# A change to a kernel

A Trainium2 kernel in raw Bass. Each change is traced through the code before it is run; then its result is given, and at the end why.

## The inputs

From the reference program:

~~~python
D_MODEL = 1024
BATCH = 1
SEQ = 512
DEPTH = 1
GRID_W = 64
CTX_LEN = 256
NA_HEADS = 8
NA_HEAD_DIM = 64
NA_WIDTH = NA_HEADS * NA_HEAD_DIM
NA_KH = 8
NA_KW = 16
NA_QB_W = 16
NA_KB_W = NA_QB_W + NA_KW
NA_NCB = GRID_W // NA_QB_W
HG_HEADS = 4
HG_DK = 128
HG_WIDTH = HG_HEADS * HG_DK
HG_CHUNK = 64
MIX_WIDTH = NA_WIDTH + HG_WIDTH
IN_COLS = 3 * NA_WIDTH + 5 * HG_WIDTH
PEER_HEADS = 8
PEER_NKEYS = 128
PEER_EXPERTS = PEER_NKEYS * PEER_NKEYS
PEER_TOPK = 16
PEER_DQ = 256
PEER_BLOCK = 128
N_MOD = 6
EPS = 1e-6
DEPTH_2 = 2
BLOCK = 128
RET_HEADS = 4
RET_DIM = 128
SB_HEADS = 8
SB_DIM = 64
DIFF_HEADS = 8
DIFF_DIM = 64
REL_BUCKETS = 32
REL_MAX_DIST = 128
D_FF = 2816
CONV_W = 3
ALPHA = (2 * DEPTH_2) ** 0.25
BETA = (8 * DEPTH_2) ** -0.25
LN_EPS = 1e-5
ROPE_BASE = 10000.0
RET_W = RET_HEADS * RET_DIM
SB_W = SB_HEADS * SB_DIM
EVEN_IN = 4 * RET_W + 3 * SB_W
EVEN_SPLITS = [RET_W, 2 * RET_W, 3 * RET_W, 4 * RET_W, 4 * RET_W + SB_W, 4 * RET_W + 2 * SB_W]
def setup_inputs(seed=0):
    out = dict(first_inputs(seed))
    for name, value in second_inputs(seed + 1).items():
        if name != "x":
            out[name + "_2"] = value
    return out
def setup_inputs(seed=0):
    import zlib
    import numpy as np
    out = dict(_drawn_inputs(seed))
    spreads = {}
    factors = {'b_mod': 4.555,
     'norm1': 4.495,
     'norm2': 13.128,
     'na_rpb': 8.0,
     'hg_lb': 4.556,
     'hg_norm': 5.717,
     'lam_q1_2': 8.0,
     'lam_k1_2': 8.0,
     'lam_q2_2': 42.44,
     'lam_k2_2': 33.528,
     'subln_g_2': 27.516,
     'conv_b_2': 6.339}
    for name, (base, spread) in spreads.items():
        noise = np.random.default_rng([zlib.crc32(name.encode()), seed]).standard_normal(out[name].shape)
        drawn = base * np.exp(spread * noise) if base else spread * noise
        out[name] = jnp.asarray(drawn.astype(out[name].dtype))
    for name, factor in factors.items():
        out[name] = (out[name] * factor).astype(out[name].dtype)
    return out
~~~

## The kernel

This version passes the check below. Parts that the changes do not touch are left out, as marked.

~~~python
from contextlib import ExitStack
import concourse.bass as bass
import numpy as np
from concourse import mybir
F32 = mybir.dt.float32
F32R = mybir.dt.float32r
U32 = mybir.dt.uint32
U8 = mybir.dt.uint8
ALU = mybir.AluOpType
ACT = mybir.ActivationFunctionType
AX = mybir.AxisListType
P = 128
D = 1024
KT = D // P
S = 512
# ... lines 16 to 18 left out
NCB = GRID_W // QB
# ... lines 20 to 23 left out
PEER_HEADS, NKEYS, TOPK = 8, 128, 16
SLOTS = PEER_HEADS * TOPK
TT = S // P
RET_HEADS, SB_HEADS, DIFF_HEADS = 4, 8, 8
# ... lines 28 to 66 left out
NORM_FROM = {name: KT * j for j, name in enumerate(("h1", "hc", "h2", "x2", "x3", "x4", "x5", "out"))}
# ... lines 68 to 75 left out
def build(nc, t):
    ctx = ExitStack()
    place = {}
    with ctx:
# ... lines 80 to 88 left out
        def sem(name):
            return ctx.enter_context(nc.semaphore(name))
        RING = sb("RING", [P, NSLOT, BLK * P])
        RHI = sb("RHI", [P, NSLOT, BLK * P], F32R)
        XL, XC = sb("XL", [P, KT, S]), sb("XC", [P, KT, C])
        HL, HC = sb("HL", [P, KT, S]), sb("HC", [P, KT, C])
# ... lines 95 to 101 left out
        STAT = sb("STAT", [P, S])
# ... lines 103 to 105 left out
        PS = ctx.enter_context(nc.psum_tensor("PS", [P, 8 * 512], F32))
        PEER_UV = nc.dram_tensor("peer_uv", (NKEYS * NKEYS, 2 * D), F32, kind="Internal").ap()
        def bank(b, a=0, n=512):
            return PS[:, b * 512 + a:b * 512 + a + n]
        def ar(a, n):
            return AR[:, a:a + n]
# ... lines 112 to 114 left out
        s_in = sem("inputs_landed")
        w_landed = [sem(f"chunk_landed{j}") for j in range(NSLOT)]
        chunk_used = sem("chunk_used")
        phase = sem("phase_done")
        dve_step, act_step, pool_step = sem("vector_step"), sem("scalar_step"), sem("gpsimd_step")
        w_high, w_split = sem("chunk_high_parts"), sem("chunk_split")
        x_split = sem("activations_split")
        norm_out = sem("norm_out")
        s_out = sem("output_written")
        def barrier(eng, n):
            eng.drain().then_inc(phase, 1)
            eng.wait_ge(phase, 4 * n)
# ... lines 127 to 153 left out
        VW = ar(12288, 4096).rearrange("p (a b) -> p a b", a=4)
        VC = ar(16384, 1024).rearrange("p (a b) -> p a b", a=4)
        MIX = ar(23552, 4096).rearrange("p (a b) -> p a b", a=8)
        EW = ar(27648, 3072)
        SQ = ar(0, 6144)
        def parts_at(a, n=KT):
            return over("AR", F32R, [P, n, S], a)
# ... lines 161 to 164 left out
        FACTS = (parts_at(0, FT), parts_at(FT * S, FT))
        SB_CONST = over("AR", F32R, [P, 3, P])
        SBW = 1280
        SBS = [[over("AR", F32R, [P, SBW], 512 + SBW * (2 * j + x)) for x in range(2)] for j in range(2)]
        STRIPS = [[over(n, F32R, [P, 4, S], a) for n, a in x] for x in ((("XC", 0), ("HC", 0)),
                                                                        (("AR", 12288), ("AR", 14336)))]
        FULL = ar(FT * S, FT * S).rearrange("p (a b) -> p a b", a=FT)
        def rotary(eng, steps, src, dst, tmp):
            x1, x2 = (src.rearrange("p (n x) s -> p x n s", x=2)[:, x] for x in range(2))
            y1, y2 = (dst.rearrange("p (n x) s -> p x n s", x=2)[:, x] for x in range(2))
            cos, sin = (c.unsqueeze(1).to_broadcast([P, 2, S]) for c in (COS, SIN))
# ... lines 176 to 187 left out
        HLF, HCF, XCF = (x[:].rearrange("p k s -> p (k s)") for x in (HL, HC, XC))
        BT = EW.rearrange("p (h k m) -> p h k m", h=NA_HEADS, k=NA_KH)
        HM = HLF[:, 3072:3584].bitcast(U8)
        MROWS = [ar(8192, 512), EW[:, 2048:2560], STAT[:]]
# ... lines 192 to 195 left out
        NP_ = [HLF[:, 512 * j:512 * j + 512] for j in range(4)]
        NPT = [HLF[:, 2048 + 512 * j:2560 + 512 * j] for j in range(2)]
        NBM = [HCF[:, 256 * j:256 * j + 256] for j in range(4)]
        NA_STEPS = NA_HEADS // 2 * NCB
        HALVES = [slice(0, 64), slice(64, P)]
        NEGMAX, ROWSUM, ROWINV = (SMALL[:, 32 * j:32 * j + 32] for j in range(3))
        B = HLF[:, 0:3072]
        QE, AT, QK = [ar(0, 2048), ar(2048, 2048)], [ar(4096, 2048), ar(6144, 2048)], ar(8192, 2048)
        SS = [x.rearrange("p (h n v) -> p h n v", h=HG_HEADS, n=TT) for x in (XCF, HCF)]
# ... lines 205 to 220 left out
        IDX = XCF[:, 0:512].bitcast(U32)
        GATE, RAW, GA = XCF[:, 512:1024], XCF[:, 1024:1536], XCF[:, 1536:2048]
        ROWS_UV = [ar(4096 + 2 * D * j, 2 * D) for j in range(6)] + [
            RHI_F[:, 2 * j:2 * j + 2, :].rearrange("p a b -> p (a b)") for j in range(2)]
        WEIGHT = HCF[:, 1152:1664]
        NDIAG = 8
        DIAG = HCF[:, 128:128 + NDIAG * P].rearrange("p (a b) -> p a b", a=NDIAG)
        PO = HLF.rearrange("p (a b) -> p a b", a=TT)
        four = lambda a: ar(a, 2048).rearrange("p (a b) -> p a b", a=4)
        RQ, RK, RG, SBQ, SBK, RV, SV, RQR, RKR = (four(2048 * j) for j in range(9))
        COS, SIN = ar(18432, 512), ar(18944, 512)
        DECAY = four(19456)
        PAST, NPAST, NTRI, NONE = (ar(21504 + 128 * j, 128) for j in range(4))
        SDEC = NP_
# ... lines 235 to 241 stand in the diff
        DQH = over("AR", F32R, [P, KT, S], 24576)
        DKH = [over("AR", F32R, [P, S], 28672 + S * h)[:] for h in range(4)] + [
            over("HL", F32R, [P, S], 3072 + S * h)[:] for h in range(2)] + [
            over("AR", F32R, [P, S], 16384 + S * h)[:] for h in (6, 7)]
        DLATE = 6
        MIX3S = parts_at(16384), parts_at(20480)
        DO = eight(20480)
        DV = ar(8192, 4096).rearrange("p (a b) -> p a b", a=TT)
        DP = [[x[:, a + 512 * r:a + 512 * r + 512] for r in range(2)] for x, a in ((HLF, 0), (HLF, 1024), (AR, 16384))]
        DWT = [HLF[:, 2048 + 512 * j:2560 + 512 * j] for j in range(2)]
        DNM, DRS, DRI = SMALL[:, 0:64], SMALL[:, 64:128], SMALL[:, 128:192]
        LAMS, NLAM, SUBG = SMALL[:, 192:198], SMALL[:, 198:199], SMALL[:, 199:200]
        DSS = DROOT = SMALL[:, 200:232]
        DJUNK = [STAT[:, P * j:P * j + P] for j in range(TT)]
        DBY_POOL = 7
        s_bt, s_hm, masks_ready = sem("bias_table_landed"), sem("level_masks_landed"), sem("level_masks_ready")
        s_keys, s_even, s_strip = sem("keys_landed"), sem("even_tables_landed"), sem("strips_landed")
        cs_ready, mod_ready = sem("silu_c_ready"), sem("modulation_ready")
        rows_clear, mod_rows, mod_turned = sem("modulation_rows_clear"), sem("modulation_rows"), sem("modulation_turned")
        ctx_sq, ctx_sum, ctx_root, ctx_scaled = sem("ctx_sq"), sem("ctx_sum"), sem("ctx_root"), sem("ctx_scaled")
        n1 = {"use": 0, **{k: sem(f"n1_{k}") for k in ("sq", "sum", "root", "scaled")}}
        rms_sems = {k: sem(f"rms_{k}") for k in ("res", "sq", "sum", "root", "scaled")}
        n2, nf = ({"use": j, **rms_sems} for j in range(2))
        ln_sems = {k: sem(f"ln_{k}") for k in ("res", "sq", "sum", "root", "scaled", "mean", "dev")}
        ln = [{"use": j, **ln_sems} for j in range(4)]
        def after(eng, s, key, n, per):
            eng.wait_ge(s[key], s["use"] * per + n)
        v_turned, eye_ready = sem("v_turned"), sem("eye_ready")
        proj = [sem(f"proj{j}_evacuated") for j in range(3)]
        na = {k: sem(f"na_{k}") for k in ("bias", "s", "max", "exp", "p", "t", "pt", "av", "o", "inv")}
        lb_ready = sem("lower_bound_ready")
        hg_sems = {k: sem(f"hg_{k}") for k in ("f", "lf", "ready", "qe", "at", "d", "e", "qk", "a", "p", "kd", "kt",
                                               "kz", "u")}
        hg = [{"use": d, **hg_sems} for d in range(2)]
        ho = {k: sem(f"ho_{k}") for k in ("o", "sq", "sum", "root")}
        wq_evac, ht_full, ht_evac = sem("wq_evacuated"), sem("ht_full"), sem("ht_evacuated")
        pk_s, pk_sc, pk_top, pk_exp, pk_idx = (sem(f"pk_{k}") for k in ("s", "sc", "top", "exp", "idx"))
        uv_copied, uv_copied_late = sem("peer_uv_copied"), sem("peer_uv_copied_late")
        row_landed = [sem(f"row_landed{j}") for j in range(NROW)]
        row_used, dotted = sem("rows_used"), sem("rows_dotted")
# ... lines 282 to 287 stand in the diff
        up_sems = {k: sem(f"up_{k}") for k in ("c", "half", "evac", "sg", "full", "high", "act", "down")}
        up = [{"use": l, **up_sems} for l in range(2)]
        df = {k: sem(f"df_{k}") for k in ("lam", "lams", "lame", "late", "s", "max", "exp", "w", "t", "wt", "av", "o",
                                          "squares", "root", "scaled", "scaled_last", "turned")}
        dv_evac = sem("dv_evacuated")
        def copy_rows(eng, i, done):
            rows, x = slice(COPY_ROWS * (i // 2), COPY_ROWS * (i // 2 + 1)), i % 2
            eng.dma_start(PEER_UV[rows, D * x:D * x + D], t[("peer_u", "peer_v")[x]][rows]).then_inc(done, 16)
        nc_block = ctx.enter_context(nc.Block())
        @nc_block.sync
        def _(sp):
            sp.dma_start(XL[:], t["xl"]).then_inc(s_in, 16)
            sp.dma_start(PAR[:], t["par"]).then_inc(s_in, 16)
            sp.dma_start(XC[:], t["xc"]).then_inc(s_in, 16)
# ... lines 302 to 317 left out
        def _(pool):
# ... lines 319 to 323 left out
            pool.dma_start(XCF, t["level_masks"]).then_inc(s_hm, 16)
            pool.wait_ge(s_bt, 16)
            for i in range(2 * NA_STEPS):
                pair, b = divmod(i // 2, NCB)
                h = 2 * pair + i % 2
# ... lines 329 to 337 left out
            pool.tensor_copy(HM, XCF).then_inc(masks_ready, 1)
            pool.memset(MROWS[2], 0.0).then_inc(phase, 1)
            pool.wait_ge(phase, 4 * 3)
            for d in range(2):
                s = hg[d]
                pool.memset(AT[d], 0.0).then_inc(s["at"], 1)
                after(pool, s, "ready", 1, 1)
                for y in range(14):
# ... lines 346 to 349 left out
                    ev = EW[:, 1024 * half:1024 * half + 1024].rearrange("p (n m) -> p n m", m=2 * m)
                    lo, hi = slice(0, m), slice(m, 2 * m)
# ... lines 352 to 354 left out
                    pool.tensor_tensor(ev[:, :, qs], bv[:, :, qs], ref, ALU.subtract)
                    pool.tensor_tensor(ev[:, :, ks], ref, bv[:, :, ks], ALU.subtract).then_inc(s["d"], 1)
                after(pool, s, "qk", 14, 14)
                bu, last = B.rearrange("p (u s) -> p u s", u=24), (P - 1 if d == 0 else 0)
                pool.tensor_tensor(EW.rearrange("p (u s) -> p u s", u=24),
# ... lines 360 to 369 left out
            pool.wait_ge(pk_s, 16)
            for i, (tt, lo, hi) in enumerate(PARTS):
                pool.wait_ge(pk_idx, i + 1)
                for j in range(lo, hi):
                    n = SLOTS * tt + j
                    if n >= NROW:
                        pool.wait_ge(row_used, n - NROW + 1)
                    pool.indirect_dma_start(ROWS_UV[n % NROW], None, PEER_UV,
                                            bass.IndirectOffsetOnAxis(ap=IDX[:, n:n + 1], axis=0)
                                            ).then_inc(row_landed[n % NROW], 16)
            barrier(pool, 8)
            for dst, name in ((COS, "cos"), (SIN, "sin"), (ar(19456, 2048), "decay"), (ar(21504, 512), "sb_masks")):
                pool.dma_start(dst, t[name]).then_inc(s_even, 16)
            barrier(pool, 9)
# ... lines 384 to 390 stand in the diff
            for h in range(DBY_POOL):
                pool.wait_ge(df["root"], h + 1)
                for ib in range(TT):
                    o = DO[:, h, P * ib:P * ib + P]
                    ins = pool.tensor_scalar(o, o, DROOT[:, TT * h + ib:TT * h + ib + 1], None, ALU.mult)
                ins.then_inc(df["scaled"], 1)
            for n in range(16, 18):
                barrier(pool, n)
        @nc_block.tensor
        def _(pe):
            def split(name, k):
                pe.wait_ge(x_split, SPLIT_FROM[name] + k + 1)
            def parts(c, k):
                return part(RHI, c, P * k, P), part(RLO, c, P * k, P)
            def tile(xs, k, cols=slice(None)):
                return [x[:, k, cols] for x in xs]
            def tiles(c, n, xs, name, to, free, base=0, xs2=None, to2=None, follow=None, lead=None):
# ... lines 408 to 410 left out
                for k in range(KT if together else 0):
# ... lines 412 to 414 left out
                    for i in range(together):
                        mm = three_passes(to(i), parts(c + i, k), tile(xs, k), pe, k == 0, k == KT - 1)
# ... lines 417 to 420 left out
                for i in range(together, n):
# ... lines 422 to 428 left out
                    for k in range(KT):
                        mm = three_passes(to(b), parts(c + i, k), tile(xs, k), pe, k == 0, k == KT - 1)
# ... lines 431 to 440 left out
            def token_tiles(c, stationary, first, free, base):
                if free is not None:
                    pe.wait_ge(free, base)
                for j in range(4):
                    pe.wait_ge(w_split, nth_split(c + j) + 1)
                    for i, (xs, cols) in enumerate(stationary):
                        for x in range(2):
                            k = 2 * j + x
                            w = [part(ring, c + j, 512 * x, 512) for ring in (RHI, RLO)]
                            mm = three_passes(bank(first + i), tile(xs, k, cols), w, pe, k == 0, k == KT - 1)
                    mm.then_inc(chunk_used, 1)
                return base + len(stationary)
            def token_columns(n):
                return slice(P * n, P * n + P)
            def total(b, src, ready, n=S, piece=None):
                for k in range(KT):
                    if piece is not None:
                        pe.wait_ge(ready, piece * (k + 1))
                    mm = pe.matmul(bank(b, 0, n), ONES[:], src[:, k, :], start=(k == 0), stop=(k == KT - 1))
# ... lines 460 to 473 left out
            def modulation(c, i, b):
                weights(pe, c + i)
                for k in range(KT):
                    mm = pe.matmul(row_of(bank(b), i), CS[:, 2 * k:2 * k + 2], part(RING, c + i, P * k, P),
                                   start=(k == 0), stop=(k == KT - 1), skip_group_check=True)
# ... lines 479 to 509 left out
            for i in range(10):
                pe.wait_ge(free, b - 2)
                src, n = (VW, i) if i < 8 else (VC, i - 8)
                for a in range(4):
                    mm = pe.transpose(bank(b % 3, P * a, P), src[:, a, token_columns(n)], IDN[:])
# ... lines 515 to 524 left out
            def na_scores(t):
                pair, b = divmod(t, NCB)
# ... lines 527 to 529 left out
                for x, r in enumerate(HALVES):
                    pe.matmul(bank(2 * (t % 2) + x, 256, 256), QT[r, pair, P * b:P * b + P], KC[r, pair, :],
                              start=True, stop=True)
                for x, r in enumerate(HALVES):
                    win = KL[r, pair, :].rearrange("p (r w) -> p r w", r=ROWS)[:, :, KC0[b]:KC0[b] + KB]
                    pe.matmul(bank(2 * (t % 2) + x, 0, 256), QT[r, pair, P * b:P * b + P], win, start=True, stop=False)
# ... lines 536 to 546 left out
            def na_values(t):
                pair, b = divmod(t, NCB)
# ... lines 549 to 551 left out
                for j, w in enumerate((2 * b, 2 * b + 1, 8, 9)):
                    for x, r in enumerate(HALVES):
                        mm = pe.matmul(bank(6 + t % 2, 0, P)[r, :], V[:, w, 64 * (2 * pair + x):64 * (2 * pair + x) + 64],
                                       NPT[x][:, P * j:P * j + P], start=(j == 0), stop=(j == 3), skip_group_check=True)
                mm.then_inc(na["av"], 1)
# ... lines 557 to 571 left out
            for d in range(2):
# ... lines 573 to 590 left out
                for b in range(6):
                    for j in range(4):
                        a = 512 * b + P * j
                        mm = pe.transpose(PS[:, a:a + P], EW[:, a:a + P], IDN[:])
# ... lines 595 to 612 left out
            for h in range(HG_HEADS):
                pe.wait_ge(ho["sq"], h + 1)
                pe.matmul(bank((4, 5, 1, 0)[h]), ONES[:], HLF[:, 2048 + 512 * h:2560 + 512 * h], start=True,
# ... lines 616 to 624 left out
            def turn_tokens(i):
                tt, half = divmod(i, 2)
# ... lines 627 to 657 left out
                if k >= 3:
                    after(pe, nf, "res", k - 2, KT)
                for tt in range(TT):
                    mm = pe.transpose(bank(k % 3, P * tt, P), PO[:, tt, P * k:P * k + P], IDN[:])
                mm.then_inc(po_t, 1)
            for k in range(KT):
                rms(nf)(k)
            passing(pe, 9)
            keep_clock(5, 13)
            free = proj[1]
            b = 0
            for name in ("rq", "rk", "rg", "sq", "sk"):
                b = tiles(FIRST[name], 4, X2S, "x2", main, free, b)
            for name, first in (("rv", 4), ("sv", 0)):
# ... lines 672 to 700 stand in the diff
            for h in range(RET_HEADS):
                pe.wait_ge(rt["sq"], h + 1)
                pe.matmul(bank(4 + h), ONES[:], RSQ[:, h, :], start=True, stop=True).then_inc(rt["var"], 1)
            keep_clock(0, 12)
            barrier(pe, 11)
# ... lines 706 to 719 stand in the diff
                b = 3 * (h % 2)
                npast, ntri, none = (SB_CONST[:, n, :] for n in range(3))
                def add(bb, at, n, lhs, a):
                    for x in SBS[h % 2]:
                        mm = pe.matmul(bank(b + bb, at, n), lhs, x[:, a:a + n], start=False, stop=True,
                                       skip_group_check=True)
                    return mm
                pe.matmul(bank(b, 0, 512), IDN_R[:], npast.unsqueeze(1).to_broadcast([P, 4, P]), start=False, stop=True,
                          skip_group_check=True)
                add(0, 0, 512, ntri, 0)
                add(1, 0, 384, ntri, 512)
                add(2, 0, 384, ntri, 896)
                add(1, 0, 384, none, 128)
                add(1, 128, 256, none, 896)
                add(1, 256, 128, none, 1152)
# ... lines 735 to 750 stand in the diff
                if h + 1 < SB_HEADS:
# ... lines 752 to 761 stand in the diff
            variance(ln[0])
            passing(pe, 13)
            keep_clock(5, 15)
            def ffn(l):
                u, c0 = up[l], FIRST[f"up{l}"]
                pe.wait_ge(w_split, nth_split(c0 + 2) + 1)
                pe.wait_ge(u["evac"], 2 * FT * l + 3)
                for k in range(KT):
                    split(("x3", "x5")[l], k)
                    for j in range(3):
                        mm = three_passes(bank(j), parts(c0 + j, k), tile(XFS, k), pe, k == 0, k == KT - 1)
                        if k == KT - 1:
                            mm.then_inc(chunk_used, 1)
                weights_up(pe, u, c0, 0, 3)
# ... lines 776 to 821 left out
            def df_scores(i):
                h, ib = divmod(i, TT)
# ... lines 824 to 828 left out
                q, k = slice(P * ib, P * ib + P), slice(0, n)
                to = [bank(2 * (i % 2) + x, 0, n) for x in range(2)]
                for x in range(2):
                    for m, y in enumerate(STRIPS):
                        pe.matmul(to[x], IDN_R[:], y[h // 4][:, h % 4, S - n:S], start=(m == 0), stop=False)
                for a, b, last in ((DQH[:, h], DKH[h], False), (DQH[:, h], DKL[:, h], False), (DQL[:, h], DKH[h], True)):
                    for x in range(2):
                        r = slice(64 * x, 64 * x + 64)
                        mm = pe.matmul(to[x], a[r, q], b[r, k], start=False, stop=last)
# ... lines 838 to 845 left out
            def df_values(i):
                h, ib = divmod(i, TT)
# ... lines 848 to 855 left out
                mm.then_inc(df["av"], 1)
# ... lines 857 to 865 left out
            def turn_head(h):
# ... lines 867 to 876 left out
                mm.then_inc(df["turned"], 1)
# ... lines 878 to 888 left out
        def _(act):
# ... lines 890 to 892 left out
            def root(out, src, scale, eps):
                steps.done(act.activation(out, src, ACT.Ln, scale=scale, bias=par(eps)))
                steps.wait()
                return act.activation(out, out, ACT.Exp, scale=-0.5)
            def rms(s, gain, shift, to):
                act.preload_act_table_set(LN_EXP)
                for k in range(KT):
                    after(act, s, "res", k + 1, KT)
                    act.activation(ar(S * k, S), XL[:, k, :], ACT.Square).then_inc(s["sq"], 1)
                after(act, s, "sum", 1, 1)
                root(STAT[:], bank(6), 1.0 / D, "eps").then_inc(s["root"], 1)
                scale(s, gain, shift, to)
            def scale(s, gain, shift, to):
                for k in range(KT):
                    after(act, s, "scaled", k + 1, KT)
                    act.activation(to[:, k, :], HL[:, k, :], ACT.Identity, scale=gain(k), bias=shift(k)).then_inc(norm_out, 1)
            def layer_norm(s, g, b):
                act.preload_act_table_set(LN_EXP)
                for k in range(KT):
                    after(act, s, "dev", k + 1, KT)
                    act.activation(ar(S * k, S), HL[:, k, :], ACT.Square).then_inc(s["sq"], 1)
# ... lines 914 to 916 left out
            def evacuate_rows(n, c, b):
                act.wait_ge(rows_clear, (1, 2, 2)[n])
                for q in range(4):
                    chunk(c + 4 * q + 3)
                    rows = slice(32 * q, 32 * q + 2)
# ... lines 922 to 924 left out
            act.activation(SQ[:, 4096:6144], XCF, ACT.Square).then_inc(ctx_sq, 1)
# ... lines 926 to 969 left out
            for d, name in enumerate(("zf", "zb")):
# ... lines 971 to 984 left out
            for t in range(NA_STEPS + 2):
                if t >= 2:
                    for x in range(2):
                        act.wait_ge(na["t"], 2 * t + x - 3)
                        if t >= 3:
                            act.wait_ge(na["av"], t - 2)
                        act.activation(NPT[x], bank(4 + x), ACT.Copy).then_inc(na["pt"], 1)
                if t < NA_STEPS:
                    for x in range(2):
# ... lines 994 to 997 left out
                        act.activation(NP_[i % 4], bank(2 * (t % 2) + x), ACT.Exp, bias=NEGMAX[:, i:i + 1],
                                       accum_out=ROWSUM[:, i:i + 1]).then_inc(na["exp"], 1)
            barrier(act, 3)
            for d in range(2):
# ... lines 1002 to 1006 left out
                act.activation(EW, EW, ACT.Ln).then_inc(s["lf"], 1)
                after(act, s, "ready", 1, 1)
                act.activation(QE[d], B[:, 0:2048], ACT.Exp).then_inc(s["qe"], 1)
                last = P - 1 if d == 0 else 0
                act.activation(EB[d].unsqueeze(2), B.rearrange("p (u s) -> p u s", u=24)[:, :, last:last + 1],
                               ACT.Exp).then_inc(s["qe"], 1)
                for y in range(14):
                    after(act, s, "d", y + 1, 15)
                    e = EW[:, 1024 * (y % 2):1024 * (y % 2) + 1024]
                    act.activation(e, e, ACT.Exp).then_inc(s["e"], 1)
                after(act, s, "d", 15, 15)
                act.activation(EW, EW, ACT.Exp).then_inc(s["e"], 1)
# ... lines 1019 to 1023 left out
            for h in range(HG_HEADS):
                act.wait_ge(ho["o"], h + 1)
                act.activation(HLF[:, 512 * h:512 * h + 512], bank(h), ACT.Copy)
                act.activation(HLF[:, 2048 + 512 * h:2560 + 512 * h], bank(h), ACT.Square).then_inc(ho["sq"], 1)
            for h in range(HG_HEADS):
                act.wait_ge(ho["sum"], h + 1)
                root(EW[:, 512 * h:512 * h + 512], bank((4, 5, 1, 0)[h]), 1.0 / P, "eps").then_inc(ho["root"], 1)
# ... lines 1031 to 1035 left out
            for i in range(16 + 2):
# ... lines 1037 to 1041 left out
                if i >= 2:
                    q = i - 2
                    if q < 2 * TT:
                        tt, half = divmod(q, 2)
# ... lines 1046 to 1050 left out
            def top_exp(i):
                lo, hi = PARTS[i][1:]
                act.wait_ge(pk_top, i + 1)
                act.activation(EXPV[:, lo:hi], EXPV[:, lo:hi], ACT.Exp).then_inc(pk_exp, 1)
            top_exp(0)
            for tt in range(TT):
                for j in range(0, SLOTS, 2):
# ... lines 1058 to 1060 left out
                    for i, (tile_of, lo, hi) in enumerate(PARTS):
# ... lines 1062 to 1079 left out
            rms(nf, lambda k: par("norm_f")[:, k:k + 1], lambda k: 0.0, XL)
            barrier(act, 9)
            free = proj[1]
            b = 0
            for name, dst, func, by in (("rq", RQ, ACT.Copy, 1.0), ("rk", RK, ACT.Copy, 1.0), ("rg", RG, ACT.Silu, 1.0),
                                        ("sq", SBQ, ACT.Copy, 0.125), ("sk", SBK, ACT.Copy, 1.0)):
                for i in range(4):
                    chunk(FIRST[name] + i)
                    act.activation(dst[:, i, :], bank(b % 3), func, scale=by).then_inc(free, 1)
                    b += 1
            for name, dst, first in (("rv", RV, 4), ("sv", SV, 0)):
                chunk(FIRST[name] + 3)
                for i in range(TT):
                    act.activation(dst[:, i, :], bank(first + i), ACT.Copy).then_inc(free, 1)
# ... lines 1094 to 1100 stand in the diff
                act.activation(RSQ[:, h, :], RO[:, h, :], ACT.Square).then_inc(rt["sq"], 1)
            for h in range(RET_HEADS):
                act.wait_ge(rt["var"], h + 1)
                root(RST[:, h, :], bank(4 + h), 1.0 / P, "ln_eps").then_inc(rt["root"], 1)
            barrier(act, 11)
            wide = lambda a: PS[:, a * 512:(a + 2) * 512].rearrange("p (n s) -> p n s", n=2)[:, :, 0:384]
# ... lines 1107 to 1116 stand in the diff
                    act.wait_ge(st["read"], h - 1)
                x = SBL[h % 2]
                act.activation(x[:, 0:512], bank(3 * (h % 2)), ACT.Abs)
                steps.done(act.activation(tail(x), wide(3 * (h % 2) + 1), ACT.Abs))
                steps.wait()
                steps.done(act.activation(x, x, ACT.Exp, scale=-1.0))
                steps.wait()
                act.activation(x, x, ACT.Ln, bias=par("one")).then_inc(st["l"], 1)
                if h >= 1:
                    sb_exp(h - 1)
            sb_exp(SB_HEADS - 1)
            barrier(act, 12)
            def ln_params(name, l):
                a = PCOL[name][0] + KT * l
                return PAR[:, a:a + KT]
            def ffn(l):
                u, cw, cb = up[l], PCOL["conv_w"][0] + 3 * 2 * FT * l, PCOL["conv_b"][0] + 2 * FT * l
                c0 = FIRST[f"up{l}"]
                def pair(g, j):
# ... lines 1136 to 1145 left out
                with act.Fori(0, 2 * FT // BLK) as g:
                    for j in range(4):
                        pair(g, j)
                for j in range(2 * FT % BLK // 2):
                    pair(2 * FT // BLK, j)
# ... lines 1151 to 1163 left out
            act.activation(LAMS[:, 2:4], bank(7, 0, 2), ACT.Exp).then_inc(df["lame"], 1)
# ... lines 1165 to 1168 left out
            for i in range(n_df + 4):
                if i < n_df:
# ... lines 1171 to 1174 left out
                    for x in range(2):
                        act.activation(DP[i % 3][x][:, 0:n], bank(2 * (i % 2) + x, 0, n), ACT.Exp,
                                       bias=DNM[:, 2 * i + x:2 * i + x + 1],
                                       accum_out=DRS[:, 2 * i + x:2 * i + x + 1]).then_inc(df["exp"], 1)
                if 2 <= i < n_df + 2:
# ... lines 1180 to 1182 left out
                    if k >= 2:
                        act.wait_ge(df["av"], k - 1)
                    act.activation(DWT[k % 2][:, 0:n], bank(4 + k % 2, 0, n), ACT.Copy).then_inc(df["wt"], 1)
                if i >= 4:
                    k = i - 4
                    act.wait_ge(df["av"], k + 1)
# ... lines 1189 to 1199 left out
        def _(dve):
# ... lines 1201 to 1215 left out
            def split_tile(x, hi, lo, to, n=1):
                steps.done(dve.tensor_copy(hi, x))
                steps.wait()
                dve.tensor_tensor(lo, x, hi.bitcast(F32), ALU.subtract).then_inc(to, n)
# ... lines 1220 to 1222 left out
            def split_mix(*which):
                for k in which or range(KT):
                    split_tile(MIX[:, k, :], MIXS[0][:, k, :], MIXS[1][:, k, :], x_split)
            def finish(s, src, name, x, parts):
                after(dve, s, "root", 1, 1)
                for k in range(KT + 2):
                    if k < KT:
                        dve.tensor_tensor(HL[:, k, :], src[:, k, :], STAT[:], ALU.mult).then_inc(s["scaled"], 1)
# ... lines 1231 to 1270 left out
            for t in range(NA_STEPS + 3):
# ... lines 1272 to 1284 left out
                if t >= 3:
                    pair, b = divmod(t - 3, NCB)
                    dve.wait_ge(na["av"], t - 2)
                    dve.tensor_copy(MIX[:, pair, :].rearrange("p (r w) -> p r w", r=ROWS)[:, :, QB * b:QB * b + QB],
# ... lines 1289 to 1296 left out
            for d in range(2):
# ... lines 1298 to 1305 left out
                dve.tensor_scalar(EW, Z[d], LN_MIN, None, ALU.max).then_inc(s["f"], 1)
                after(dve, s, "lf", 1, 1)
                turn = (lambda x: x) if d == 0 else (lambda x: x[:, ::-1])
                for u in range(24):
                    dve.tensor_tensor_scan(turn(B[:, P * u:P * u + P]), ONES[:], turn(EW[:, P * u:P * u + P]), 0.0,
# ... lines 1311 to 1314 left out
                after(dve, s, "at", 1, 1)
# ... lines 1316 to 1322 left out
                for y in range(14):
                    m, a = 1 << (y // 2), 1024 * (y % 2)
                    view = lambda x: x[:, a:a + 1024].rearrange("p (n m) -> p n m", m=2 * m)
                    lo, hi = slice(0, m), slice(m, 2 * m)
# ... lines 1327 to 1329 left out
                    dve.tensor_tensor(view(QK)[:, :, qs], view(EW)[:, :, qs], view(HQ)[:, :, qs], ALU.mult)
                    dve.tensor_tensor(view(QK)[:, :, ks], view(EW)[:, :, ks], view(Z[d])[:, :, ks],
# ... lines 1332 to 1335 left out
                dve.tensor_tensor(EW, EW, Z[d], ALU.mult).then_inc(s["kd"], 1)
# ... lines 1337 to 1349 left out
            for h in range(HG_HEADS):
                o, r = HLF[:, 512 * h:512 * h + 512], EW[:, 512 * h:512 * h + 512]
# ... lines 1352 to 1354 left out
                dve.scalar_tensor_tensor(MIX[:, 4 + h, :], o, par("hg_norm")[:, h:h + 1], G[:, h, :], ALU.mult, ALU.mult)
# ... lines 1356 to 1402 left out
            def best_pairs(i, between):
# ... lines 1404 to 1407 left out
                heads, cols = range(h0, h1), slice(lo, hi)
                both = slice(2 * lo, 2 * hi)
# ... lines 1410 to 1433 left out
                by_head = lambda x: x[:, cols].rearrange("p (h k) -> p h k", k=TOPK)
# ... lines 1435 to 1437 left out
                steps.done(dve.tensor_scalar(POSH[:, cols], POS[:, cols], 4, None, ALU.logical_shift_right))
                steps.done(dve.tensor_scalar(POSL[:, cols], POS[:, cols], 15, None, ALU.bitwise_and))
                steps.wait()
                steps.done(dve.tensor_copy(POSHF[:, cols], POSH[:, cols]))
                steps.done(dve.tensor_copy(POSLF[:, cols], POSL[:, cols]))
# ... lines 1443 to 1445 left out
                for e, rank in ((eq, POSHF), (eq2, POSLF)):
                    steps.done(dve.tensor_tensor(e.rearrange("p (n a) -> p n a", a=TOPK),
                                                 rank[:, cols].unsqueeze(2).to_broadcast([P, n, TOPK]), ranks, ALU.is_equal))
                    between(2)
                steps.wait()
                for x, e in enumerate((eq, eq2)):
                    ev = e.rearrange("p (h k a) -> p h k a", k=TOPK, a=TOPK)
                    steps.done(dve.tensor_tensor(ev, ev, keys[:, :, x, :].unsqueeze(2).to_broadcast(grid), ALU.mult))
                    between(2)
                steps.wait()
                for e, sel in ((eq, SEL1), (eq2, SEL2)):
                    steps.done(dve.tensor_reduce(sel[:, cols], e.rearrange("p (n a) -> p n a", a=TOPK), AX.X, ALU.add))
                    between(2)
                steps.wait()
                one = slice(SLOTS * tt + lo, SLOTS * tt + hi)
                dve.scalar_tensor_tensor(IDX[:, one], SEL1[:, cols], float(NKEYS), SEL2[:, cols], ALU.mult,
# ... lines 1462 to 1488 left out
                dve.wait_ge(po_t, k + 1)
                dve.scalar_tensor_tensor(XL[:, k, :], bank(k % 3), MOD[:, 40 + k, 0:1], XL[:, k, :], ALU.mult,
                                         ALU.add).then_inc(nf["res"], 1)
            first_chunks("rq")
            normed(nf, "x2", XL, X2S)
            barrier(dve, 9)
            chunks("rq", ahead)
            for name in ("rk", "rg"):
                chunks(name)
            dve.wait_ge(s_even, 64)
            dve.wait_ge(proj[1], 4)
            rotary(dve, steps, RQ, RQR, XCF)
            for name in ("sq", "sk", "rv", "sv"):
# ... lines 1502 to 1513 stand in the diff
                                         ).then_inc(rt["dev"], 1)
            for h in range(RET_HEADS):
                dve.wait_ge(rt["root"], h + 1)
                steps.done(dve.tensor_tensor(RO[:, h, :], RO[:, h, :], RST[:, h, :], ALU.mult))
                steps.wait()
                dve.tensor_tensor(MIX[:, h, :], RO[:, h, :], RG[:, h, :], ALU.mult)
            barrier(dve, 11)
# ... lines 1521 to 1530 stand in the diff
                steps.done(dve.scalar_tensor_tensor(x[:, 0:512], bank(3 * (h % 2)), 0.0, l[:, 0:512], ALU.max, ALU.add))
                steps.done(dve.scalar_tensor_tensor(tail(x), wide(3 * (h % 2) + 1), 0.0, tail(l), ALU.max, ALU.add))
                steps.wait()
                diag = x[:, 0:512].rearrange("p (n s) -> p n s", n=4)
                dve.tensor_tensor(diag, diag, PAST.unsqueeze(1).to_broadcast([P, 4, P]), ALU.mult).then_inc(st["read"], 1)
                dve.wait_ge(st["read"], h + 1)
# ... lines 1537 to 1545 stand in the diff
                    while split < min(tile_end(k) + ahead + 1, n_chunks):
                        split_chunk(c + split)
                        split += 1
                    ready(k)
                    dve.scalar_tensor_tensor(XL[:, k, :], XL[:, k, :], ALPHA, bank(k % 3), ALU.mult, ALU.add
                                             ).then_inc(s["res"], 1)
                layer_norm(s, *norm)
            def mix_out(name, s, *norm):
                c = FIRST[name]
                residual(s, c, KT, ahead, lambda k: k, lambda k: dve.wait_ge(chunk_used, c + k + 1), *norm)
            def ffn(l, *norm):
                u, cw, c0 = up[l], PCOL["conv_w"][0] + 3 * 2 * FT * l, FIRST[f"up{l}"]
                def pair(g, j):
                    for x in (2 * j, 2 * j + 1):
                        split_chunk(c0 + x + ahead, g, BLK)
                        dve.wait_ge(u["c"], g * BLK + (2 * FT * l + x + 1))
                        dve.scalar_tensor_tensor(HL[:, x, 1:S], bank(x % 4, 0, S - 1),
                                                 PAR[:, bass.ds(g * BLK + (cw + 2 * FT + x), 1)], HL[:, x, 1:S],
                                                 ALU.mult, ALU.add).then_inc(u["half"], 1)
                        dve.wait_ge(u["half"], g * BLK + (2 * FT * l + x + 1))
                        dve.scalar_tensor_tensor(HL[:, x, 2:S], bank(x % 4, 0, S - 2),
                                                 PAR[:, bass.ds(g * BLK + (cw + x), 1)], HL[:, x, 2:S],
# ... lines 1568 to 1575 left out
                with dve.Fori(0, 2 * FT // BLK) as g:
                    for j in range(4):
                        pair(g, j)
                for j in range(2 * FT % BLK // 2):
                    pair(2 * FT // BLK, j)
# ... lines 1581 to 1655 left out
            for h in range(DIFF_HEADS):
                hi, lo = (x[:, h, :] for x in MIX3S)
                dve.wait_ge(df["turned"], h + 1)
# ... lines 1659 to 1675 left out
def constants():
# ... lines 1677 to 1697 left out
    ang = (np.arange(S, dtype=f)[None, :] * inv[:, None]).astype(f)
    t["cos"], t["sin"] = (np.tile(g(ang).astype(f), (2, 1)) for g in (np.cos, np.sin))
    log_g = np.log(1.0 - 2.0 ** (-5.0 - np.arange(RET_HEADS)))
    rel = np.arange(S)[None, :] - i[:, None]
# ... lines 1702 to 1706 left out
    dist = i[:, None] + S - P - np.arange(S)[None, :]
# ... lines 1708 to 1712 left out
def layout(a):
# ... lines 1714 to 1737 left out
    for j, name in enumerate(("lam_q1_2", "lam_k1_2", "lam_q2_2", "lam_k2_2")):
# ... lines 1739 to 1752 left out
    return {"wstream": np.concatenate([stream[n] for n, _ in SECTIONS]),
# ... lines 1754 to 1758 left out
            "decay": k["decay"].reshape(P, RET_HEADS, S),
            **{n: k[n] for n in ("ident", "ones", "level_masks", "cos", "sin", "sb_masks")}}
def kernel(**inputs):
# ... lines 1762 to 1768 left out
    t["out"] = nc.dram_tensor("out_x", (P, KT, S), F32, kind="ExternalOutput").ap()
    build(nc, t)
    r = run_bass_kernel_spmd(nc, [arrays], core_ids=[0])
    return r.results[0]["out_x"].transpose(2, 1, 0).reshape(1, S, D)
~~~

## The check

Each version is built for the chip and then run in the instruction-level simulator with its race detector on. The run must end, and the outputs must be finite and agree with the reference within bounds. A version can fail by a data race, a semaphore race, a deadlock, NaN or inf, wrong values, a read of memory that it has not written, or a refusal by the build. The simulator fills memory that was never written with NaN and refuses most reads of bytes that still belong to an earlier tile. The race detector takes semaphore waits and drains, with what follows from them, as order. Queue order serves between TensorE's matmuls and transposes, except in the row-tile case below; on another engine it does not order a compute instruction's write after an earlier compute instruction's read, whatever the distance. It also counts as data races, when nothing orders them, two engines on one PSUM bank and 32-partition quadrant, reads included; two matmuls from different row tiles of one tiling mode into one bank and quadrant; and two Pool instructions in which different Q7 cores both read or both write the same 16 partitions, the cores being counted from each operand's start partition. A wait on an engine's compute instruction covers its earlier compute instructions. Most reads of SBUF or PSUM bytes last written under another tensor's name are refused, padding included.

## Change 1, to the kernel above

~~~diff
--- before.py
+++ after.py
@@ -235,7 +235,10 @@
         RO = EW[:, 0:2048].rearrange("p (a b) -> p a b", a=4)
         RSQ = HLF[:, 0:2048].rearrange("p (a b) -> p a b", a=4)
         RST = HLF[:, 2048:4096].rearrange("p (a b) -> p a b", a=4)
-        SBL, SBP, SBA = [HLF[:, 0:SBW], EW[:, 0:SBW]], [HLF[:, SBW:2 * SBW], EW[:, SBW:2 * SBW]], HLF[:, 2 * SBW:3 * SBW]
+        SBL, SBP = [HLF[:, 0:SBW], EW[:, 0:SBW]], [HLF[:, SBW:2 * SBW], EW[:, SBW:2 * SBW]]
+        SBA = [HLF[:, 2 * SBW:3 * SBW], ar(14336, SBW), ar(14336 + SBW, SBW)]
+        SBQ_TURNED, SBK_TURNED = (x.rearrange("p (a b) -> p a b", a=4) for x in (XCF, HCF))
+        RT_BANKS = [(0, 1), (2, 7)]
         eight = lambda a: ar(a, 4096).rearrange("p (a b) -> p a b", a=8)
         DQL, DKL = over("AR", F32R, [P, KT, S], 0), over("AR", F32R, [P, KT, S], 4096)
         DK, STRIP = eight(4096), eight(12288)
@@ -282,6 +285,7 @@
         gelu, weight_ready, gate_ready = sem("gelu"), sem("weight_ready"), sem("gate_ready")
         diag_ready, po_evac, po_t = sem("diag_ready"), sem("po_evacuated"), sem("po_transposed")
         strip_split = sem("strips_split")
+        sb_turned = sem("stick_breaking_halves_turned")
         rt = {k: sem(f"rt_{k}") for k in ("s", "d", "av", "o", "sum", "dev", "sq", "var", "root")}
         sb_const = sem("sb_constants_ready")
         st = {k: sem(f"sb_{k}") for k in ("z", "l", "read", "sp", "w", "a", "o", "ev")}
@@ -384,7 +388,11 @@
             pool.wait_ge(proj[1], 8)
             pool.wait_ge(s_even, 64)
             rotary(pool, steps, RK, RKR, HCF)
-            for n in range(10, 15):
+            barrier(pool, 10)
+            for src, turned in ((SBQ, SBQ_TURNED), (SBK, SBK_TURNED)):
+                for r, to in zip(HALVES, HALVES[::-1]):
+                    pool.dma_start(turned[to], src[r]).then_inc(sb_turned, 16)
+            for n in range(11, 15):
                 barrier(pool, n)
             pool.dma_start(STRIP, t["strips"]).then_inc(s_strip, 16)
             barrier(pool, 15)
@@ -672,29 +680,33 @@
                 b = token_tiles(FIRST[name], [(X2S, token_columns(n)) for n in range(TT)], first, free, b)
             keep_clock(7, 8)
             barrier(pe, 10)
-            def rt_scores(i):
-                h, j = divmod(i, TT)
-                r = slice(64 * (h % 2), 64 * (h % 2) + 64)
-                if i >= 3:
-                    pe.wait_ge(rt["d"], i - 2)
+            def rt_scores(t):
+                pair, j = divmod(t, TT)
+                if t >= 2:
+                    pe.wait_ge(rt["d"], 2 * t - 2)
                 for x in range(2):
-                    a = 2 * (h // 2) + x
-                    mm = pe.matmul(bank(i % 3, 0, S - P * j), RKR[r, a, P * j:P * j + P], RQR[r, a, P * j:S],
-                                   start=(x == 0), stop=(x == 1))
-                mm.then_inc(rt["s"], 1)
-            def rt_values(i):
-                h, j = divmod(i, TT)
-                pe.wait_ge(rt["d"], i + 1)
-                if j == 0 and h >= 2:
-                    pe.wait_ge(rt["o"], h - 1)
-                pe.matmul(bank(3 + h % 2, P * j, S - P * j), RV[:, j, P * h:P * h + P], SDEC[i % 3][:, 0:S - P * j],
-                          start=(j == 0), stop=(j == TT - 1), skip_group_check=True).then_inc(rt["av"], 1)
-            n_rt = RET_HEADS * TT
-            for i in range(n_rt + 2):
-                if i < n_rt:
-                    rt_scores(i)
-                if i >= 2:
-                    rt_values(i - 2)
+                    a = 2 * pair + x
+                    for y, r in enumerate(HALVES):
+                        mm = pe.matmul(bank(RT_BANKS[t % 2][y], 0, S - P * j), RKR[r, a, P * j:P * j + P],
+                                       RQR[r, a, P * j:S], start=(x == 0), stop=(x == 1))
+                        if x == 1:
+                            mm.then_inc(rt["s"], 1)
+            def rt_values(t):
+                pair, j = divmod(t, TT)
+                for y in range(2):
+                    h = 2 * pair + y
+                    pe.wait_ge(rt["d"], 2 * t + y + 1)
+                    if j == 0 and pair == 1:
+                        pe.wait_ge(rt["o"], y + 1)
+                    pe.matmul(bank(3 + y, P * j, S - P * j), RV[:, j, P * h:P * h + P],
+                              SDEC[(2 * t + y) % 4][:, 0:S - P * j], start=(j == 0), stop=(j == TT - 1),
+                              skip_group_check=True).then_inc(rt["av"], 1)
+            rt_steps = RET_HEADS // 2 * TT
+            for t in range(rt_steps + 1):
+                if t < rt_steps:
+                    rt_scores(t)
+                if t >= 1:
+                    rt_values(t - 1)
             pe.wait_ge(rt["o"], RET_HEADS)
             for h in range(RET_HEADS):
                 pe.matmul(bank(h), ONES[:], RO[:, h, :], start=True, stop=True).then_inc(rt["sum"], 1)
@@ -706,14 +718,22 @@
             def sb_scores(h):
                 if h >= 2:
                     pe.wait_ge(st["a"], h - 1)
-                r, a, b = slice(64 * (h % 2), 64 * (h % 2) + 64), h // 2, 3 * (h % 2)
-                for j in range(4):
-                    pe.matmul(bank(b, P * j, P), SBK[r, a, P * j:P * j + P], SBQ[r, a, P * j:P * j + P],
-                              start=(j == 0), stop=True, skip_group_check=True)
-                for j, bb, at in ((0, b + 1, 0), (1, b + 2, 0), (2, b + 2, 256)):
-                    mm = pe.matmul(bank(bb, at, S - P * (j + 1)), SBK[r, a, P * j:P * j + P],
-                                   SBQ[r, a, P * (j + 1):S], start=(at == 0), stop=True, skip_group_check=True)
-                mm.then_inc(st["z"], 1)
+                if h == 0:
+                    pe.wait_ge(sb_turned, 64)
+                a, b = h // 2, 3 * (h % 2)
+                own, other = HALVES[h % 2], HALVES[1 - h % 2]
+                def score(j, k, q, r, bb, at, cols, start):
+                    return pe.matmul(bank(bb, at, cols.stop - cols.start), k[r, a, P * j:P * j + P], q[r, a, cols],
+                                     start=start, stop=True, skip_group_check=True)
+                def diagonal(j):
+                    score(j, SBK_TURNED, SBQ_TURNED, other, b, P * j, slice(P * j, P * j + P), j == 0)
+                score(1, SBK, SBQ, own, b + 2, 0, slice(256, S), True)
+                diagonal(0)
+                diagonal(1)
+                score(0, SBK, SBQ, own, b + 1, 0, slice(128, S), True)
+                diagonal(2)
+                diagonal(3)
+                score(2, SBK_TURNED, SBQ_TURNED, other, b + 2, 256, slice(384, S), False).then_inc(st["z"], 1)
             def sb_weights(h):
                 pe.wait_ge(sb_const, 1)
                 pe.wait_ge(st["sp"], h + 1)
@@ -735,16 +755,17 @@
                 add(2, 0, 256, none, 256)
                 add(2, 128, 128, none, 1152)
                 add(2, 256, 128, none, 384).then_inc(st["w"], 1)
-            def sb_values(h):
-                pe.wait_ge(st["a"], h + 1)
-                if h >= 2:
-                    pe.wait_ge(st["ev"], h - 1)
-                r = slice(64 * (h % 2), 64 * (h % 2) + 64)
+            def sb_values(p):
+                pe.wait_ge(st["a"], 2 * p + 2)
+                if p >= 2:
+                    pe.wait_ge(st["ev"], p - 1)
                 for n, (j, at, a, w) in enumerate(((0, 0, 0, 128), (0, 128, 512, 384), (1, 128, 128, 128),
                                                    (1, 256, 896, 256), (2, 256, 256, 128), (2, 384, 1152, 128),
                                                    (3, 384, 384, 128))):
-                    mm = pe.matmul(bank(6 + h % 2, at, w)[r, :], SV[:, j, 64 * h:64 * h + 64], SBA[:, a:a + w],
-                                   start=(n == 0), stop=(n == 6), skip_group_check=True)
+                    for y, r in enumerate(HALVES):
+                        h = 2 * p + y
+                        mm = pe.matmul(bank(6 + p % 2, at, w)[r, :], SV[:, j, 64 * h:64 * h + 64], SBA[h % 3][:, a:a + w],
+                                       start=(n == 0), stop=(n == 6), skip_group_check=True)
                 mm.then_inc(st["o"], 1)
             sb_scores(0)
             for h in range(SB_HEADS):
@@ -752,10 +773,10 @@
                     sb_scores(h + 1)
                 if h == 0:
                     keep_clock(7, 18)
-                if h >= 1:
-                    sb_values(h - 1)
                 sb_weights(h)
-            sb_values(SB_HEADS - 1)
+                if h >= 2 and h % 2 == 0:
+                    sb_values(h // 2 - 1)
+            sb_values(SB_HEADS // 2 - 1)
             barrier(pe, 12)
             keep_clock(5, 28)
             tiles(FIRST["out_e"], KT, MIXS, "mix2", main, ln[0], follow=mean(ln[0]))
@@ -1094,7 +1115,7 @@
             barrier(act, 10)
             act.preload_act_table_set(LN_EXP)
             for h in range(RET_HEADS):
-                act.wait_ge(rt["av"], TT * (h + 1))
+                act.wait_ge(rt["av"], 2 * TT * (h // 2) + 2 * TT - 1 + h % 2)
                 act.activation(RO[:, h, :], bank(3 + h % 2), ACT.Copy).then_inc(rt["o"], 1)
             for h in range(RET_HEADS):
                 act.wait_ge(rt["dev"], h + 1)
@@ -1107,10 +1128,10 @@
             tail = lambda x: x[:, 512:SBW].rearrange("p (n s) -> p n s", n=2)
             def sb_exp(h):
                 act.wait_ge(st["w"], h + 1)
-                if h >= 1:
-                    act.wait_ge(st["o"], h)
-                act.activation(SBA[:, 0:512], bank(3 * (h % 2)), ACT.Exp)
-                act.activation(tail(SBA), wide(3 * (h % 2) + 1), ACT.Exp).then_inc(st["a"], 1)
+                if h >= 3:
+                    act.wait_ge(st["o"], (h - 1) // 2)
+                act.activation(SBA[h % 3][:, 0:512], bank(3 * (h % 2)), ACT.Exp)
+                act.activation(tail(SBA[h % 3]), wide(3 * (h % 2) + 1), ACT.Exp).then_inc(st["a"], 1)
             for h in range(SB_HEADS):
                 act.wait_ge(st["z"], h + 1)
                 if h >= 2:
@@ -1502,12 +1523,13 @@
                 chunks(name)
             barrier(dve, 10)
             for i in range(RET_HEADS * TT):
-                h, j = divmod(i, TT)
-                n = S - P * j
+                pair, j = divmod(i // 2, TT)
+                h, n = 2 * pair + i % 2, S - P * j
                 dve.wait_ge(rt["s"], i + 1)
-                if i >= 3:
-                    dve.wait_ge(rt["av"], i - 2)
-                dve.tensor_tensor(SDEC[i % 3][:, 0:n], bank(i % 3, 0, n), DECAY[:, h, 0:n], ALU.mult).then_inc(rt["d"], 1)
+                if i >= 4:
+                    dve.wait_ge(rt["av"], i - 3)
+                dve.tensor_tensor(SDEC[i % 4][:, 0:n], bank(RT_BANKS[i // 2 % 2][i % 2], 0, n), DECAY[:, h, 0:n],
+                                  ALU.mult).then_inc(rt["d"], 1)
             for h in range(RET_HEADS):
                 dve.wait_ge(rt["sum"], h + 1)
                 dve.scalar_tensor_tensor(RO[:, h, :], bank(h), -1.0 / P, RO[:, h, :], ALU.mult, ALU.add
@@ -1521,10 +1543,9 @@
             wide = lambda a: PS[:, a * 512:(a + 2) * 512].rearrange("p (n s) -> p n s", n=2)[:, :, 0:384]
             tail = lambda x: x[:, 512:SBW].rearrange("p (n s) -> p n s", n=2)
             dve.tensor_copy(SB_CONST[:], ar(21504 + P, 3 * P).rearrange("p (n s) -> p n s", n=3)).then_inc(sb_const, 1)
-            def sb_out(h):
-                r = slice(64 * (h % 2), 64 * (h % 2) + 64)
-                dve.wait_ge(st["o"], h + 1)
-                dve.tensor_copy(MIX[r, 4 + h // 2, :], bank(6 + h % 2)[r, :]).then_inc(st["ev"], 1)
+            def sb_out(p):
+                dve.wait_ge(st["o"], p + 1)
+                dve.tensor_copy(MIX[:, 4 + p, :], bank(6 + p % 2)).then_inc(st["ev"], 1)
             for h in range(SB_HEADS):
                 x, l = SBP[h % 2], SBL[h % 2]
                 dve.wait_ge(st["l"], h + 1)
@@ -1537,9 +1558,9 @@
                 if h >= 2:
                     dve.wait_ge(st["w"], h - 1)
                 split_tile(x, SBS[h % 2][0][:], SBS[h % 2][1][:], st["sp"])
-                if h >= 1:
-                    sb_out(h - 1)
-            sb_out(SB_HEADS - 1)
+                if h >= 3 and h % 2 == 1:
+                    sb_out((h - 3) // 2)
+            sb_out(SB_HEADS // 2 - 1)
             barrier(dve, 12)
             def residual(s, c, n_chunks, split, tile_end, ready, *norm):
                 for k in range(KT):
~~~

### Trace

1. Hunks in order.
- Layout: `SBA` becomes three buffers (HLF 2560:3840, AR 14336:15616, AR 15616:16896). `SBQ_TURNED`/`SBK_TURNED` lie over XC/HC, and `RT_BANKS` names banks 0, 1, 2, 7.
- A new semaphore `sb_turned`.
- Pool: four DMAs after barrier 10, each +16.
- PE retention: heads in pairs; banks 0/1, 2/7 for scores and 3/4 for values; `rt` counts s, d, av, o.
- PE `sb_scores`: diagonals and one strip move to the turned copies; banks b, b+1, b+2.
- PE `sb_values`: by pair, banks 6/7, counts a, ev, o; later call places.
- ACT: the `rt["av"]` count; `sb_exp` over three slots.
- DVE: the retention loop with four SDEC slots; `sb_out` by pair.

2. Layout. RQR is `four(14336)`, AR 14336:16384, and RKR is 16384:18432. SBA[1] and SBA[2] cover RQR and the first 512 columns of RKR. Their last readers are the retention score matmuls, before barrier 11; `sb_exp` writes after barrier 11 on ACT. The barriers order it. SV ends at 14336, so it is untouched. SBS ends at 512+5120=5632, below SBQ at 6144. All SBA writes and reads go by the names AR and HL.

3. Turned copies. Is XC or HC still in use? `rotary(dve, steps, RQ, RQR, XCF)` and Pool's with HCF precede barrier 10, and the DMAs follow it. Each DMA moves `src[r]`, [64, 4, 512], into the opposite half; together the four write all 2048 columns of both buffers on all partitions. ACT wrote SBQ and SBK before barrier 10. PE reads only after `pe.wait_ge(sb_turned, 64)`, the sum of all four increments, so the early-completion hazard of a shared DMA semaphore, which the Trainium skill's DMA page describes, cannot meet it: only the full total passes. The strips come to XC/HC after later barriers, which PE reaches after that wait. Closed.

4. Retention scores. t=0 writes banks 0 and 1, t=1 banks 2 and 7, t=2 waits d>=2, t=7 waits d>=12. Step t-2's two products end at d=2t-2, which matches. Row tile 0 always uses banks 0 and 2, row tile 64 banks 1 and 7, so no bank holds two row tiles. `s` rises in y order to 2t+y+1, and DVE trip i waits s>=i+1 and reads `RT_BANKS[i // 2 % 2][i % 2]`: i=5 is t=2, y=1, bank 1. Correct. Bank 7's earlier clock-keeping ends before barrier 10.

5. Retention slots and values. Trip i=4 reuses SDEC[0] and waits av>=1, the value of i=0; i=15 waits av>=12, the value of i=11, the same slot. Values at t wait d>=2t+y+1. For pair 1, j=0, y=0 waits o>=1 and y=1 waits o>=2. ACT's counts are 7, 8, 15, 16; head 0's last value is i=6, av=7, and head 2's is i=14, av=15. Cycle? PE at t=4 runs scores(4) with d>=6; i=5 needs s=6 and av>=2, both given. values(4) needs o=1, from av=7 issued at loop trip 4. No cycle. Bank 7 is reused for variance only after all d.

6. `sb_values` and SBA reuse. `sb_exp(3)` overwrites head 0's slot and waits o>=1 (pair 0); h=4 waits 1 for head 1; h=5 waits 2 for head 2; h=7 waits 3 for head 4. All correct. PE's values(0) comes after weights(2) and needs a>=2; values(1) after weights(4) needs a>=4, where exp(3) needs o=1, already issued. values(2) at h=6 needs a>=6 and ev>=1; exp(5) needs o=2, and DVE's sb_out(0) runs at h=3. values(3) needs a=8; exp(7) needs o=3, from values(2). No deadlock. The two halves of an output use different quadrants of the bank, both with full 128-row contractions, and each starts its own quadrants at n=0. `MIX[:, 4 + p, :]` takes head 2p in the low half and 2p+1 in the high one. Values agree.

7. `sb_scores`, head 0: b=0, own = partitions 0:64, other = 64:128. The order is:
- `score(1, SBK, SBQ, own, b + 2, 0, slice(256, S), True)`: row tile 0, bank 2, columns 0:256.
- diagonals 0 and 1: row tile 64, bank 0.
- score(0): row tile 0, bank 1, columns 0:384.
- diagonals 2 and 3: row tile 64, bank 0.
- `score(2, SBK_TURNED, SBQ_TURNED, other, b + 2, 256, slice(384, S), False)`: row tile 64, bank 2, columns 256:384.
Data are right: turned[other] holds the own half, and the shapes fit. In queue order, score(1) clears bank 2's bits and score(2) overwrites columns 256:384.

8. Does anything order score(1) against score(2)? Both contract over 64 rows and write 128 output partitions, so they are one tiling mode, from row tiles 0 and 64, and each writes all four quadrants of bank 2. Inside `sb_scores` there is no wait, drain or increment between them; only score(2) increments `st["z"]`. Queue order serves TensorE except between different row tiles of one tiling mode in one bank and quadrant. No full-array matmul stands between the two. The Trainium skill's PSUM page says different row tiles may not access one bank at the same time and that software must synchronise them; its tiling section says matmuls of different row tiles run concurrently. Disjoint columns do not help, since the conflict is by bank and quadrant.

9. Could the distance save it? Five matmuls stand between, and the TensorE page says matmuls start and finish in program order. That makes a real overlap unlikely, but the check grants order by waits, drains and queue order only, and excepts different row tiles of one tiling mode in one bank and quadrant from the last. The removed `sb_scores` used a single row tile `r` for all three banks of a head, so it had no such pair. Head 1 repeats the pairing with the tiles swapped in bank 5, and every later head does likewise.

10. Forecast. Turned copies, retention pairing, SBA rotation and the DVE/ACT counts all close. The remaining fault is the pair of unordered matmuls from row tiles 0 and 64 into bank b+2, present on every schedule from head 0. The expected first failure is a data race of PSUM bank kind; a pass remains possible only if the detector gives weight to the intervening matmuls.

Verdict before the run: it fails with a data race (chance of passing: 27 in 100).

### Result

The version failed with a data race.

~~~text
PsumBankConflict: PSUM bank conflict (core 0): PE WRITE(PS) and the earlier PE WRITE(PS) both use PSUM bank 2, partitions 0-31, and nothing orders them: the earlier instruction is PE instruction #5046 and engine PE is only synchronized with PE instructions through #5045. PSUM collision: two Tensor Engine matmuls from different row tiles (stationary operands at SBUF partitions 0 and 64, tiling mode 64x128) write the same PSUM bank quadrant (partitions 0-127 and 0-127) without ordering. The PE array runs different row tiles of one tiling mode concurrently; on trn2 this is NRT error 1004 (PSUM_COLLISION) at 4 or more fp32 columns per matmul and silently wrong sums at 1-2 columns.
Prior Instruction I-8875 :  PE Matmult wait:S[stick_breaking_halves_turned]>=64 out=[dt.float32@PS_set+1024:[[4096, 128], [1, 256]]] in=[dt.float32@AR_set+6400:[[30720, 64], [1, 256]], dt.float32@AR_set+8320:[[30720, 64], [1, 128]]] start_tensor_calc=True stop_tensor_calc=True tile_size=(64, 128) tile_position=(0, 0) 
Current Instruction I-8881 :  PE Matmult out=[dt.float32@PS_set+1280:[[4096, 128], [1, 128]]] in=[dt.float32@XC_set+131456:[[2048, 64], [1, 128]], dt.float32@HC_set+131328:[[2048, 64], [1, 128]]] start_tensor_calc=False stop_tensor_calc=True tile_size=(64, 128) tile_position=(64, 0)  update:S[sb_z]++1
~~~

## Trying a fix

Step 8 found this fault: I-8875 is head 0's score(1), tile_position (0, 0), and I-8881 is score(2), tile_position (64, 0), both in PSUM bank 2. One row tile must own bank b + 2; moving only score(2) to `own` leaves the diagonals on the turned copies.

~~~diff
--- before.py
+++ after.py
@@ -734,5 +734,5 @@
                 diagonal(2)
                 diagonal(3)
-                score(2, SBK_TURNED, SBQ_TURNED, other, b + 2, 256, slice(384, S), False).then_inc(st["z"], 1)
+                score(2, SBK, SBQ, own, b + 2, 256, slice(384, S), False).then_inc(st["z"], 1)
             def sb_weights(h):
                 pe.wait_ge(sb_const, 1)
~~~

Banks b + 1 and b + 2 now belong to `own` and bank b to `other`; heads of one parity keep that mapping, so queue order serves inside each bank. Operand values, columns, start flags and the `st["z"]` count stay the same. The remaining risk is a fault hidden behind the first, in the paired values or the three `SBA` slots, or completion of the diagonals under a wait on score(2), which the check's rules cover. These counts appear to close. Chance of passing: 90 in 100.

The patched version passed the check.

The pass confirms that one row tile per bank of a head removes the conflict, and the check found no second fault behind it; the patched version was not run on a chip. One row tile for bank b + 2 is not the only cure: a PE wait on the completion of score(1) before score(2) would order the pair too. This is a cure without added order. It gives up the even spread: `own` now takes 768 score columns of a head and `other` 512, against 640 each. Moving score(1) to the turned copies instead would also give bank b + 2 one row tile.

## Why change 1 failed

The deciding rule is the check's: TensorE queue order does not serve between two matmuls from different row tiles of one tiling mode that write one bank and quadrant. The PSUM page of the Trainium skill has the chip's side, that different row tiles may not access one bank at once and software must synchronise them. Before the change, the single `r` of `sb_scores` kept all three banks of a head in one row tile.

A real overlap on a chip would raise the collision error. Whether one is left with five matmuls in between was not run, so harm to a chip is unclear.

The trace in hindsight. Step 8 decided it, by asking what orders score(1) against score(2) across row tiles; step 7 had given the banks, columns and tiles, and step 9's count of five matmuls between is right. The result settles step 10's doubt whether the intervening matmuls count: they do not. The pass of the patched version fits steps 3 to 6, whose turned copies, retention pairs and SBA slots it keeps.

To carry over. When matmuls are spread over several row tiles for concurrency, list for each PSUM bank and quadrant the row tile of every matmul that writes it; two from different row tiles of one tiling mode need a wait or a drain, or an order that follows from one, between them, even with disjoint columns and other matmuls in between.
